# Two-bank PSUM tiles for the projections, with wider evacuations and SBUF re-budgeted to make room

A Trainium2 kernel in Tile, reviewed for correctness before it was run.

## The reference

~~~python
import jax, jax.numpy as jnp
from jax import lax
import numpy as np
D_MODEL = 1024
BATCH = 1
SEQ = 256
DEPTH = 2
CHUNK = 64
Q_BLOCK = 128
HEAD_DIM = 64
N_HEADS_FOX = 6
N_HEADS_SB = 5
N_HEADS_DSA = 5
W_FOX = N_HEADS_FOX * HEAD_DIM
W_SB = N_HEADS_SB * HEAD_DIM
W_DSA = N_HEADS_DSA * HEAD_DIM
KV_LATENT = 128
N_IDX_HEADS = 4
IDX_DIM = 64
TOPK_MAX = 256
ROPE_THETA = 500000.0
ROPE_DIM = HEAD_DIM // 4
D_FF = 2816
N_BRANCH = 3
EPS = 1e-6
D_IN = 3 * W_FOX + N_HEADS_FOX + 3 * W_SB + W_DSA + KV_LATENT + N_IDX_HEADS * IDX_DIM + IDX_DIM + N_IDX_HEADS + N_BRANCH * D_MODEL
kernel_name = "hybrid_fox_stickbreak_dsa_macaron"
def _in_sizes():
    return [W_FOX, W_FOX, W_FOX, N_HEADS_FOX,
            W_SB, W_SB, W_SB,
            W_DSA, KV_LATENT, N_IDX_HEADS * IDX_DIM, IDX_DIM, N_IDX_HEADS,
            N_BRANCH * D_MODEL]
def _split_points():
    pts, acc = [], 0
    for s in _in_sizes()[:-1]:
        acc += s
        pts.append(acc)
    return pts
def rmsnorm(x, g):
    xf = x.astype(jnp.float32)
    y = xf * lax.rsqrt(jnp.mean(xf * xf, axis=-1, keepdims=True) + EPS)
    return (y * g.astype(jnp.float32)).astype(x.dtype)
def swiglu(h, w_gu, w_down):
    g, u = jnp.split(h @ w_gu, 2, axis=-1)
    return (jax.nn.silu(g) * u) @ w_down
def rope_tables(seq):
    pos = jnp.arange(seq, dtype=jnp.float32)
    inv = ROPE_THETA ** (-jnp.arange(0, ROPE_DIM, 2, dtype=jnp.float32) / ROPE_DIM)
    ang = pos[:, None] * inv[None, :]
    return jnp.cos(ang), jnp.sin(ang)
def partial_rope(x, cos, sin):
    half = ROPE_DIM // 2
    x1 = x[..., :half].astype(jnp.float32)
    x2 = x[..., half:ROPE_DIM].astype(jnp.float32)
    c = cos[None, :, None, :]
    s = sin[None, :, None, :]
    r1 = (x1 * c - x2 * s).astype(x.dtype)
    r2 = (x2 * c + x1 * s).astype(x.dtype)
    return jnp.concatenate([r1, r2, x[..., ROPE_DIM:]], axis=-1)
def forgetting_attention(q, k, v, f_logit):
    B, S, H, Dh = q.shape
    scale = Dh ** -0.5
    c = jnp.cumsum(jax.nn.log_sigmoid(f_logit.astype(jnp.float32)), axis=1)
    c = c.transpose(0, 2, 1)
    outs = []
    for start in range(0, S, Q_BLOCK):
        end = start + Q_BLOCK
        s = jnp.einsum('bqhd,bkhd->bhqk', q[:, start:end], k[:, :end]).astype(jnp.float32) * scale
        bias = c[:, :, start:end, None] - c[:, :, None, :end]
        t_pos = jnp.arange(start, end)
        s_pos = jnp.arange(end)
        mask = s_pos[None, :] <= t_pos[:, None]
        p = jax.nn.softmax(jnp.where(mask, s + bias, -jnp.inf), axis=-1)
        outs.append(jnp.einsum('bhqk,bkhd->bqhd', p.astype(v.dtype), v[:, :end]))
    return jnp.concatenate(outs, axis=1)
def stick_breaking_attention(q, k, v):
    B, S, H, Dh = q.shape
    scale = Dh ** -0.5
    outs = []
    for start in range(0, S, Q_BLOCK):
        end = start + Q_BLOCK
        z = jnp.einsum('bqhd,bkhd->bhqk', q[:, start:end], k[:, :end]).astype(jnp.float32) * scale
        t_pos = jnp.arange(start, end)
        s_pos = jnp.arange(end)
        mask = s_pos[None, :] < t_pos[:, None]
        log_1m = jnp.where(mask, jax.nn.log_sigmoid(-z), 0.0)
        acc = lax.cumsum(log_1m, axis=3, reverse=True) - log_1m
        a = jnp.where(mask, jnp.exp(jax.nn.log_sigmoid(z) + acc), 0.0)
        outs.append(jnp.einsum('bhqk,bkhd->bqhd', a.astype(v.dtype), v[:, :end]))
    return jnp.concatenate(outs, axis=1)
def dsa_attention(q, k, v, iq, ik, iw):
    B, S, H, Dh = q.shape
    scale = Dh ** -0.5
    chunk_id = jnp.arange(S) // CHUNK
    topk = min(TOPK_MAX, S // 4)
    outs = []
    for start in range(0, S, Q_BLOCK):
        end = start + Q_BLOCK
        kk = min(topk, end)
        q_chunk = chunk_id[start:end]
        rel = jax.nn.relu(jnp.einsum('bqhd,bkd->bqhk', iq[:, start:end], ik[:, :end]).astype(jnp.float32))
        score = jnp.einsum('bqhk,bqh->bqk', rel, iw[:, start:end].astype(jnp.float32))
        admissible = chunk_id[None, :end] <= q_chunk[:, None]
        score = jnp.where(admissible[None], score, -jnp.inf)
        _, sel = lax.top_k(score, kk)
        valid = chunk_id[sel] <= q_chunk[None, :, None]
        k_sel = jax.vmap(lambda kb, ib: kb[ib])(k[:, :end], sel)
        v_sel = jax.vmap(lambda vb, ib: vb[ib])(v[:, :end], sel)
        s = jnp.einsum('bqhd,bqkd->bqhk', q[:, start:end], k_sel).astype(jnp.float32) * scale
        p = jax.nn.softmax(jnp.where(valid[:, :, None, :], s, -jnp.inf), axis=-1)
        outs.append(jnp.einsum('bqhk,bqkd->bqhd', p.astype(v.dtype), v_sel))
    return jnp.concatenate(outs, axis=1)
def hybrid_mixer(h, w_in, b_forget, g_kv, w_kv_up, g_idx_k, w_up_fox, w_up_sb, w_up_dsa, w_out, cos, sin):
    B, S, _ = h.shape
    (q_a, k_a, v_a, f_a, q_b, k_b, v_b, q_c, c_kv, q_i, k_i, w_i, gates) = jnp.split(h @ w_in, _split_points(), axis=-1)
    heads = lambda t, n: t.reshape(B, S, n, HEAD_DIM)
    y_a = forgetting_attention(heads(q_a, N_HEADS_FOX), heads(k_a, N_HEADS_FOX), heads(v_a, N_HEADS_FOX), f_a + b_forget)
    y_b = stick_breaking_attention(heads(q_b, N_HEADS_SB), heads(k_b, N_HEADS_SB), heads(v_b, N_HEADS_SB))
    k_c, v_c = jnp.split(rmsnorm(c_kv, g_kv) @ w_kv_up, 2, axis=-1)
    q_c = partial_rope(heads(q_c, N_HEADS_DSA), cos, sin)
    k_c = partial_rope(k_c[:, :, None, :], cos, sin)[:, :, 0]
    q_i = partial_rope(q_i.reshape(B, S, N_IDX_HEADS, IDX_DIM), cos, sin)
    k_i = partial_rope(rmsnorm(k_i, g_idx_k)[:, :, None, :], cos, sin)[:, :, 0]
    y_c = dsa_attention(q_c, k_c, v_c, q_i, k_i, w_i)
    g_a, g_b, g_c = jnp.split(jax.nn.sigmoid(gates), N_BRANCH, axis=-1)
    merged = (g_a * (y_a.reshape(B, S, W_FOX) @ w_up_fox)
              + g_b * (y_b.reshape(B, S, W_SB) @ w_up_sb)
              + g_c * (y_c.reshape(B, S, W_DSA) @ w_up_dsa))
    return merged @ w_out
def setup_inputs(seed: int = 0) -> dict:
    key = jax.random.key(seed)
    ks = jax.random.split(key, 20)
    f32 = jnp.float32
    nrm = lambda k, shape, fan_in: jax.random.normal(k, shape, f32) * (fan_in ** -0.5)
    gain = lambda k, shape: 1.0 + 0.02 * jax.random.normal(k, shape, f32)
    return {
        "x": jax.random.normal(ks[0], (BATCH, SEQ, D_MODEL), f32),
        "g_ffn1": gain(ks[1], (DEPTH, D_MODEL)),
        "w_ffn1_gu": nrm(ks[2], (DEPTH, D_MODEL, 2 * D_FF), D_MODEL),
        "w_ffn1_down": nrm(ks[3], (DEPTH, D_FF, D_MODEL), D_FF),
        "g_mix": gain(ks[4], (DEPTH, D_MODEL)),
        "w_in": nrm(ks[5], (DEPTH, D_MODEL, D_IN), D_MODEL),
        "b_forget": 2.0 + 0.5 * jax.random.normal(ks[6], (DEPTH, N_HEADS_FOX), f32),
        "g_kv_latent": gain(ks[7], (DEPTH, KV_LATENT)),
        "w_kv_up": nrm(ks[8], (DEPTH, KV_LATENT, 2 * HEAD_DIM), KV_LATENT),
        "g_idx_k": gain(ks[9], (DEPTH, IDX_DIM)),
        "w_up_fox": nrm(ks[10], (DEPTH, W_FOX, D_MODEL), W_FOX),
        "w_up_sb": nrm(ks[11], (DEPTH, W_SB, D_MODEL), W_SB),
        "w_up_dsa": nrm(ks[12], (DEPTH, W_DSA, D_MODEL), W_DSA),
        "w_out": nrm(ks[13], (DEPTH, D_MODEL, D_MODEL), D_MODEL),
        "g_ffn2": gain(ks[14], (DEPTH, D_MODEL)),
        "w_ffn2_gu": nrm(ks[15], (DEPTH, D_MODEL, 2 * D_FF), D_MODEL),
        "w_ffn2_down": nrm(ks[16], (DEPTH, D_FF, D_MODEL), D_FF),
        "g_final": gain(ks[17], (D_MODEL,)),
    }
def reference(x, g_ffn1, w_ffn1_gu, w_ffn1_down, g_mix, w_in, b_forget, g_kv_latent, w_kv_up, g_idx_k,
              w_up_fox, w_up_sb, w_up_dsa, w_out, g_ffn2, w_ffn2_gu, w_ffn2_down, g_final):
    cos, sin = rope_tables(x.shape[1])
    for l in range(DEPTH):
        x = x + 0.5 * swiglu(rmsnorm(x, g_ffn1[l]), w_ffn1_gu[l], w_ffn1_down[l])
        x = x + hybrid_mixer(rmsnorm(x, g_mix[l]), w_in[l], b_forget[l], g_kv_latent[l], w_kv_up[l], g_idx_k[l],
                             w_up_fox[l], w_up_sb[l], w_up_dsa[l], w_out[l], cos, sin)
        x = x + 0.5 * swiglu(rmsnorm(x, g_ffn2[l]), w_ffn2_gu[l], w_ffn2_down[l])
    return rmsnorm(x, g_final)
_drawn_inputs = setup_inputs
def setup_inputs(seed=0):
    import zlib
    import numpy as np
    out = dict(_drawn_inputs(seed))
    spreads = {}
    factors = {'g_ffn1': 2.717, 'g_kv_latent': 7.307, 'g_idx_k': 3.103, 'g_ffn2': 4.167, 'g_final': 2.881}
    for name, (base, spread) in spreads.items():
        noise = np.random.default_rng([zlib.crc32(name.encode()), seed]).standard_normal(out[name].shape)
        drawn = base * np.exp(spread * noise) if base else spread * noise
        out[name] = __import__('jax').numpy.asarray(drawn.astype(out[name].dtype))
    for name, factor in factors.items():
        out[name] = (out[name] * factor).astype(out[name].dtype)
    return out
~~~

## The kernel before

This version passed the check below.

Parts that the change does not touch are left out, as marked.

~~~python
from contextlib import ExitStack
import numpy as np
import concourse.bass as bass
import concourse.tile as tile
from concourse import mybir
from concourse._compat import with_exitstack
from concourse.masks import make_identity
F32 = mybir.dt.float32
F32R = mybir.dt.float32r
BF16 = mybir.dt.bfloat16
F16 = mybir.dt.float16
I32 = mybir.dt.int32
AF = mybir.ActivationFunctionType
ALU = mybir.AluOpType
AX = mybir.AxisListType
PSUM = bass.MemoryType.PSUM
P = 128
D = 1024
SEQ = 256
NT = SEQ // P
DEPTH = 2
DFF = 2816
HD = 64
HA, HB, HC = 6, 5, 5
WA, WB, WC = HA * HD, HB * HD, HC * HD
NIH = 4
CHUNK = 64
TOPK = 64
ROPE = 16
THETA = 500000.0
EPS = 1e-6
SCALE = HD ** -0.5
NEG = -1.0e30
TAKEN = -3.0e38
QA, KA, VA, FA = 0, 384, 768, 1152
QB, KB, VB = 1158, 1478, 1798
QC, CKV, QI, KI, WI, GATES = 2118, 2438, 2566, 2822, 2886, 2890
PQC, PCKV, PQI, PKI, PWI, PVA, PFA, PVB, PR = 0, 320, 448, 704, 768, 772, 1156, 1162, 1482
D_IN = GATES + 3 * D
NB = P
FF_CHUNKS = [(i * 512, 512) for i in range(4)] + [(2048, 384), (2432, 384)]
IN_GROUPS = [(QI, 324), (VA, 390), (QC, 448), (KA, 384), (QA, 384), (QB, 384), (QB + 384, 256), (VB, 320)]
SW, SX, SY, SM = 8192.0, 4.0, 16.0, 16.0
MS_MIN, MS_MAX, G_MIN, G_MAX, LOW_MIN = 2.0 ** -6, 2.0 ** 10, 2.0 ** -8, 8.0, 0.5
class Guard:
    def __init__(self, nc, pool, flag, n_weights, n_others, norms):
        self.nc, self.pool, self.flag = nc, pool, flag
        self.n, self.w, self.o, self.m = n_weights, 0, n_weights, 0
        self.sums = pool.tile([P, n_weights + n_others], F32, tag="sums", name="sums")
        self.ms = pool.tile([P, norms, NT], F32, tag="gms", name="gms")
# ... lines 51 to 61 left out
    def verdict(self, ident, ones, gains, ps):
# ... lines 63 to 66 left out
        ok = self.pool.tile([P, nt + 2 * k + 2 * 48 + 1], F32, tag="gok", name="gok")
# ... lines 68 to 88 left out
        low = self.pool.tile([P, 2], F32, tag="glow", name="glow")
# ... lines 90 to 95 left out
def tile_trunk(ctx, tc, io, out):
    pool = ctx.enter_context(tc.tile_pool(name="gp", bufs=1))
    flag = pool.tile([P, 2], I32, tag="flag", name="flag")
    trunk(tc, io, out, flag)
    bad = tc.nc.values_load(flag[:1, :1], min_val=0, max_val=1)
    with tc.If(bad != 0):
        trunk(tc, io, out, None)
@with_exitstack
def trunk(ctx, tc, io, out, flag):
    nc = tc.nc
    wide = flag is None
    DT = F32R if wide else F16
    sw, sx, sy, sm = (1.0,) * 4 if wide else (SW, SX, SY, SM)
    cp = ctx.enter_context(tc.tile_pool(name="cp", bufs=1))
    wp = ctx.enter_context(tc.tile_pool(name="wp", bufs=1))
    sp = ctx.enter_context(tc.tile_pool(name="sp", bufs=1))
    pp = ctx.enter_context(tc.tile_pool(name="pp", bufs=1, space=PSUM))
    guard = None if wide else Guard(nc, cp, flag, 256, 80, 3 * DEPTH)
    def behind(i, *firsts):
        for f in firsts:
            tc.add_manual_dep(i.ins, f.ins.name, mybir.DependencyInfo(
                mybir.DependencyClass.NoSync, mybir.DependencyReason.DATA), reason="issue order")
        return i
    def chain(first, *a, **k):
        return behind(nc.tensor.matmul(*a, **k), first)
    def mmt(name):
        return pp.tile([P, 512], F32, tag="mm", bufs=4, name=name)
    def tpt(name):
        return pp.tile([P, 512], F32, tag="tp", bufs=2, name=name)
    def att(name):
        return pp.tile([P, 512], F32, tag="at", bufs=2, name=name)
    def t512(name, dt=F32):
        return sp.tile([P, 512], dt, tag="t512", bufs=6, name=name)
    def small(shape, name, bufs=8, tag=None):
        return sp.tile(shape, F32, tag=tag or "sm%d" % int(np.prod(shape[1:])), bufs=bufs, name=name)
    def down_chunks(dn, l):
        if dn == "w_ffn2_down" and l == DEPTH - 1:
            return [(0, 512), (512, 256), (768, 256)]
        return [(0, 512), (512, 512)]
    chunks = []
    for l in range(DEPTH):
        def add(nm, r, c, n):
            chunks.append((nm, l, r, c, n))
        def add_ffn(gu, dn):
            for c, n in FF_CHUNKS:
                add(gu, D, c, n)
                add(gu, D, DFF + c, n)
            for c, n in down_chunks(dn, l):
                add(dn, DFF, c, n)
        add_ffn("w_ffn1_gu", "w_ffn1_down")
        for c, n in IN_GROUPS:
            add("w_in", D, c, n)
        for i in range(6):
            add("w_in", D, GATES + i * 512, 512)
        for h in range(2):
            add("w_up_fox", WA, h * 512, 512)
            add("w_up_sb", WB, h * 512, 512)
            add("w_up_dsa", WC, h * 512, 512)
        for h in range(2):
            add("w_out", D, h * 512, 512)
        add_ffn("w_ffn2_gu", "w_ffn2_down")
    RAW, PIECE = 2048, 1024 if wide else 2048
    RAW_BUFS, HL_BUFS = (4, 6) if wide else (4, 7)
    raws, pieces, chunk_pieces = [], [], []
    for ci, (nm, l, r, c, n) in enumerate(chunks):
        nk = -(-r // P)
        rk = 4 if n > 256 else 8
        pk = rk // 2 if wide else rk
        cuts = [0, 1, 2, 3, 4, 6, 8] if ci == 0 else [0, 2, 4, 8] if ci == 1 else list(range(0, nk, rk)) + [nk]
        lst = []
        for k0, k1 in zip(cuts, cuts[1:]):
            ks = list(range(k0, k1))
            raws.append((ci, ks))
            for i in range(0, len(ks), pk):
                sub = ks[i:i + pk]
                lst.append(len(pieces))
                pieces.append((len(raws) - 1, i, len(sub), r // P if r % P else None, sub))
        chunk_pieces.append(lst)
        if ci == 0:
            cuts0 = len(raws)
    raw_dma = []
    state = {"raw": 0, "piece": 0, "chunk": 0}
    raw_tiles, hl_tiles = {}, {}
    def emit_raw():
        i = state["raw"]
        ci, ks = raws[i]
        nm, l, r, c, n = chunks[ci]
        src = io[nm][l]
        if ci == 0:
            if i == 0:
                raw_tiles["first"] = sp.tile([P, D // P, n], F32, tag="bigA", name="raw_first")
            t = raw_tiles["first"].rearrange("p k n -> p (k n)")[:, ks[0] * n:]
        else:
            t = wp.tile([P, RAW], F32, tag="raw", bufs=RAW_BUFS, name=f"raw{i}")
# ... lines 190 to 192 left out
        if nf:
            d = nc.sync.dma_start(t[:, :nf, :], src[r0:r0 + nf * P, c:c + n].rearrange("(k p) n -> p k n", p=P))
        if nf < len(ks):
            for p0 in (0, HD):
                d = nc.sync.dma_start(t[p0:p0 + HD, nf, :], src[r0 + nf * P:r, c:c + n])
        raw_tiles[i] = t
        raw_dma.append(d)
        state["raw"] += 1
    def plain(v):
        return v.bitcast(F32) if wide else v
    def split(hv, lv, src, scale, note):
        a = nc.scalar.activation(hv, src, AF.Copy, scale=scale)
        more = {} if note is None else {"accum_out": note}
        return a, nc.vector.scalar_tensor_tensor(lv, src, scale, plain(hv), op0=ALU.mult, op1=ALU.subtract, **more)
    def note():
        return guard and guard.other()
    def emit_piece():
# ... lines 210 to 215 left out
        hi = wp.tile([P, PIECE], DT, tag="whi", bufs=HL_BUFS, name=f"whi{i}")
        lo = wp.tile([P, PIECE], DT, tag="wlo", bufs=HL_BUFS, name=f"wlo{i}")
# ... lines 218 to 256 left out
    def project_T(nm, l, c, n, rhs, banks, ready=None):
# ... lines 258 to 262 left out
        for pi in plist:
            advance(pi)
            wh, wl = hl_tiles[pi]
            for j, k in enumerate(pieces[pi][4]):
# ... lines 267 to 269 left out
                for b in range(nb):
                    o = banks[b // 2][:, b % 2 * SEQ:(b % 2 + 1) * SEQ]
                    h, w = (v[:, j, b * P:(b + 1) * P] for v in (wh, wl))
                    ops = [(h, xh), (w, xh)] if half else [(h, xh), (h, xl), (w, xh)]
                    end = k == lastk and (b % 2 == 1 or b == nb - 1)
                    for q, (u, v) in enumerate(ops):
                        m = nc.tensor.matmul(o, u, v[:, k, :], start=(k == 0 and q == 0 and b % 2 == 0),
                                             stop=(end and q == len(ops) - 1))
                        if k == 0 and b % 2:
                            behind(m, first[b // 2])
                        elif q == 0 and k == 0:
                            first[b // 2] = m
                if (j + 1) % every(n) == 0 or j + 1 == len(pieces[pi][4]):
                    state["last"] = m
                    background()
    def every(n):
        return 2 if n > 256 else 4
    def banks_of(n, nm):
        return [mmt(f"{nm}_{i}") for i in range((n // P + 1) // 2)]
    def widths(n):
        return [(i, 2 * i, min(2, n // P - 2 * i)) for i in range((n // P + 1) // 2)]
    def pair(t, w):
        return t[:, :w * SEQ].rearrange("p (j c) -> p j c", j=w)
    def project(nm, l, c, n, lhs, outs, ready=None, rowwise=False):
        plist = next_chunk(nm, l, c, n)
# ... lines 295 to 304 left out
        if rowwise:
            for t in range(NT):
                for pi in plist:
                    advance(pi if t == 0 else plist[-1])
                    for j, k in enumerate(pieces[pi][4]):
                        product(pi, j, k, t)
# ... lines 311 to 320 left out
                    product(pi, j, k, t)
                if (j + 1) % every(n) == 0 or j + 1 == len(pieces[pi][4]):
                    background()
    x = sp.tile([P, NT, D], F32, tag="y", name="x0")
    xT = cp.tile([P, D // P, SEQ], F32, tag="xT", name="xT")
    xv = io["x"][0].rearrange("(t p) d -> p t d", p=P)
    grow0 = cp.tile([16, P], F32, tag="grow0", name="grow0")
    grow1 = cp.tile([34, P], F32, tag="grow1", name="grow1")
    gT = cp.tile([P, 50], F32, tag="gT", name="gT")
    nc.scalar.dma_start(grow0, io["g_ffn1"].rearrange("l (k p) -> (l k) p", p=P))
    table0 = nc.scalar.preload_act_table_set("natural_log_exp_and_others")
    for t in range(NT):
        nc.sync.dma_start(x[:, t, :512], xv[:, t, :512])
    emit_raw()
    emit_raw()
    nc.sync.dma_start(x[:, :, 512:], xv[:, :, 512:])
    ident = cp.tile([P, P], F32, tag="ident", name="ident")
    make_identity(nc, ident)
    def gains(rows, c, n):
        ps = tpt(f"gps{c}")
        nc.tensor.transpose(ps[:, :n], rows, ident[:n, :n])
        m = min(n, 32)
        nc.vector.tensor_scalar(gT[:, c:c + m], ps[:, :m], sx, None, op0=ALU.mult)
        if n > m:
            nc.vector.tensor_copy(gT[:, c + m:c + n], ps[:, m:n])
    def warm_up(n, *first):
        ps = mmt("warm")
        for i in range(n):
            behind(nc.tensor.matmul(ps[:, :P], ident, ident, start=True, stop=True), *first)
    warm_up(5)
    gains(grow0, 0, 16)
    mhalf = cp.tile([P, NT], F32, tag="mhalf", name="mhalf")
    nc.gpsimd.memset(mhalf, -0.5)
    negones = cp.tile([P, P], F32, tag="negones", name="negones")
    nc.gpsimd.memset(negones, -1.0)
    ones = cp.tile([P, P], F32, tag="ones", name="ones")
    nc.gpsimd.memset(ones, 1.0)
    negur = cp.tile([P, P], F32R, tag="negur", name="negur")
    fr = cp.tile([P, NT, NB], F32, tag="fr", name="fr")
    nc.gpsimd.memset(fr, 0.0)
    identb = cp.tile([P, P], BF16, tag="identb", name="identb")
    nc.gpsimd.tensor_copy(identb, ident)
    def const(nm, shape, dt=F32):
        t = cp.tile(shape, dt, tag="c_" + nm, name="c_" + nm)
        return t, io[nm]
    late = []
    mask_a, mask_b, tri, negu, fsel, rope_c, rope_s = (
        late.append(const(nm, shape, dt)) or late[-1][0] for nm, shape, dt in (
            ("mask_a", [P, P], BF16), ("mask_b", [P, 2 * P], BF16), ("tri", [P, 2, SEQ], F32), ("negu", [P, P], F32),
            ("fsel", [NB, 17], F32), ("rope_c", [P, NT, ROPE], F32), ("rope_s", [P, NT, ROPE], F32)))
    bfor = cp.tile([P, DEPTH, HA], F32, tag="bfor", name="bfor")
    gidx = cp.tile([P, DEPTH, HD], F32, tag="gidx", name="gidx")
    wkv = cp.tile([P, DEPTH, P], F32, tag="wkv", name="wkv")
    late += [(bfor, io["b_forget"].rearrange("l h -> (l h)").partition_broadcast(P)),
             (gidx, io["g_idx_k"].rearrange("l h -> (l h)").partition_broadcast(P)),
             (wkv, io["w_kv_up"].rearrange("l k n -> k l n")),
             (grow1[:16, :], io["g_mix"].rearrange("l (k p) -> (l k) p", p=P)),
             (grow1[16:32, :], io["g_ffn2"].rearrange("l (k p) -> (l k) p", p=P)),
             (grow1[32:34, :], io["g_kv_latent"])]
    def load_late():
        for i in range(8):
            yield
        for t, src in late:
            behind(nc.sync.dma_start(t, src), raw_dma[-1])
            yield
        yield
        gains(grow1, 16, 34)
        nc.scalar.copy(negur, negu)
    def power(dst, src):
        nc.gpsimd.tensor_tensor(dst, src, mhalf[:, :src.shape[-1]], op=ALU.pow)
    def split_r(hv, lv, src):
        a = nc.scalar.activation(hv, src, AF.Copy)
        return a, nc.vector.tensor_tensor(lv, src, hv.bitcast(F32), op=ALU.subtract)
    def square(src, acc, nm):
        return nc.scalar.activation(t512("sq" + nm)[:, :src.shape[-1]], src, AF.Square, accum_out=acc)
    class Norm:
        def __init__(self, gcol, nm):
            self.nm, self.gcol, self.rstd, self.R = nm, gcol, None, None
        def tiles(self):
            self.hi = sp.tile([P, D // P, SEQ], DT, tag="xThi", name="xThi" + self.nm)
            self.lo = sp.tile([P, D // P, SEQ], DT, tag="xTlo", name="xTlo" + self.nm)
        def parts(self, k, src):
            g = gT[:, self.gcol + k:self.gcol + k + 1]
            return (nc.scalar.activation(self.hi[:, k, :], src, AF.Copy, scale=g),
                    nc.vector.scalar_tensor_tensor(self.lo[:, k, :], src, g, plain(self.hi[:, k, :]),
                                                   op0=ALU.mult, op1=ALU.subtract))
        def half(self, h, add):
            if h == 0:
                self.tiles()
                self.acc = sp.tile([P, 512], F32, tag="ikT", name="acc" + self.nm)
            with tc.high_priority():
                for k in range(4 * h, 4 * h + 4):
                    if k % 2 == 0:
                        add(k // 2 % 2)
                    self.parts(k, xT[:, k, :])
            for i in range(2):
                sq = t512(f"sq{self.nm}_{h}{i}")
                nc.scalar.activation(pair(sq, 2), xT[:, 4 * h + 2 * i:4 * h + 2 * i + 2, :], AF.Square)
                if h == i == 0:
                    self.first = sq
                else:
                    nc.vector.tensor_tensor(self.acc, self.first, sq, op=ALU.add)
                    self.first = self.acc
            if h:
                self.task = Task(self.stats())
        def stats(self):
            for _ in range(3):
# ... lines 428 to 443 left out
        def scales(self, ms):
# ... lines 445 to 448 left out
            dg = sp.tile([P, NT, P], F32, tag="kcT", name="dg" + self.nm)
# ... lines 450 to 455 left out
            R = sp.tile([P, SEQ], F32, tag="R", bufs=2, name="R" + self.nm)
# ... lines 457 to 460 left out
        def need(self, rows):
            while self.R is None and (rows or self.rstd is None):
                self.task.step()
        def by_row(self, w):
            self.need(True)
            return self.R[:, None, :].to_broadcast([P, w, SEQ])
    class FirstNorm(Norm):
        def __init__(self, gcol, nm):
# ... lines 469 to 472 left out
            self.ss = sp.tile([P, NT, 2], F32, tag="ss", name="ss" + self.nm)
        def block(self, k):
# ... lines 475 to 486 left out
            if j:
                self.copies.append((k, pair(self.ps[q], 2)))
            return r
        def begin(self, ks=range(4)):
            for k in ks:
                for r in (self.block(k), state["piece"] < HL_BUFS and emit_piece()):
                    for i, j in zip(r or (), self.last):
                        behind(i, j)
                    self.last = r or self.last
            if k == 3:
                self.squares(0)
                state["hold"] = state["piece"]
            else:
                self.last = self.copy(0), self.last[1]
                self.task = Task(self.stats())
        def squares(self, h):
            for t in range(NT):
                i = behind(square(x[:, t, h * 512:(h + 1) * 512], self.ss[:, t, h:h + 1], f"{self.nm}_{h}{t}"),
                           self.last[0])
                self.last = i, self.last[1]
        def copy(self, h):
            for k, v in self.copies[2 * h:2 * h + 2]:
                i = behind(nc.scalar.copy(xT[:, k - 1:k + 1, :], v), self.last[0])
            return i
        def ready(self, k):
            if k == 3 and state.pop("hold", None):
                self.begin(range(4, 8))
        def stats(self):
# ... lines 515 to 522 left out
            yield from self.scales(ms)
    last_silu = {}
    def ffn(l, gu, dn, norm, nxt):
        ah = sp.tile([P, DFF // P, SEQ], DT, tag="bigA", name=f"ah{gu}{l}")
        al = sp.tile([P, DFF // P, SEQ], DT, tag="bigB", name=f"al{gu}{l}")
        done = {}
        def parts(s, c, n):
            for (i, j, w), st in zip(widths(n), s):
                j += c // P
                split(ah[:, j:j + w, :], al[:, j:j + w, :], pair(st, w), 1.0 / (sw * sx), note())
                yield
        for c, n in FF_CHUNKS:
            nm = f"{gu}{l}_{c}"
            g = banks_of(n, "g" + nm)
            project_T(gu, l, c, n, (norm.hi, norm.lo), g, norm.ready)
            s = []
            def gate(k):
                if s or (norm.R is None and k < 6):
                    return
                for i, _, w in widths(n):
                    st = t512(f"s{i}{nm}")
                    nc.vector.tensor_tensor(pair(st, w), pair(g[i], w), norm.by_row(w), op=ALU.mult)
                    last_silu["i"] = nc.scalar.activation(st[:, :w * SEQ], st[:, :w * SEQ], AF.Silu)
                    s.append(st)
            u = banks_of(n, "u" + nm)
            project_T(gu, l, DFF + c, n, (norm.hi, norm.lo), u, gate)
            for i, _, w in widths(n):
                nc.vector.tensor_tensor(s[i][:, :w * SEQ], u[i][:, :w * SEQ], s[i][:, :w * SEQ], op=ALU.mult)
            done[c // P] = Task(parts(s, c, n))
        def ready(k):
            if k in done:
                done[k].finish()
        def add_T(b0, w, d, R):
            tmp = t512(f"dr{b0}{dn}{l}")
            nc.vector.scalar_tensor_tensor(pair(tmp, w), pair(d, w), 0.5 * sx, R, op0=ALU.mult, op1=ALU.mult)
            nc.vector.tensor_tensor(xT[:, b0:b0 + w, :], xT[:, b0:b0 + w, :], pair(tmp, w), op=ALU.add)
        if nxt is not None:
            for c, n in down_chunks(dn, l):
                d = banks_of(n, f"d{c}{dn}{l}")
                project_T(dn, l, c, n, (ah, al), d, ready)
                nxt.half(c // 512, lambda i: add_T(c // P + 2 * i, 2, d[i], norm.by_row(2)))
            return
        half = small([P, NT], "half", 1, "half")
        nc.vector.tensor_scalar(half, norm.rstd, 0.5 * sx, None, op0=ALU.mult)
        xn["task"].finish()
        for c, n in down_chunks(dn, l):
            d = [mmt(f"d{t}{c}{dn}{l}") for t in range(NT)]
            def residual(t):
                xs = xn["x"][:, t, c:c + n]
                nc.vector.scalar_tensor_tensor(xs, d[t][:, :n], half[:, t:t + 1], xs, op0=ALU.mult, op1=ALU.add)
            if c == 768:
                if not wide:
                    advance(len(pieces) - 1)
                    Task(guard.verdict(ident, ones, gT[:, :48], tpt("verdict")))
                def ready(t):
                    residual(t)
                    finish_rows(t, c, n)
                project(dn, l, c, n, (ah, al), d, ready, rowwise=True)
                continue
            project(dn, l, c, n, (ah, al), d, ready)
            for t in range(NT):
                residual(t)
            Task(finish_part(c, n))
    xn = {}
    def by_token():
        xn["x"] = y = sp.tile([P, NT, D], F32, tag="y", name="x1")
# ... lines 589 to 596 left out
    def finish_part(c, n):
        if c == 0:
            fin["ss"] = sp.tile([P, NT, 3], F32, tag="fss", name="fss")
            fin["ms"] = sp.tile([P, NT], F32, tag="fms", name="fms")
            fin["g"] = sp.tile([P, D], F32, tag="xThi", name="gfin")
            nc.sync.dma_start(fin["g"], io["g_final"].partition_broadcast(P))
        i = c // 512
        for t in range(NT):
# ... lines 605 to 610 left out
    def finish_rows(t, c, n):
# ... lines 612 to 614 left out
        sq = fin["ss"][:, t, 2:3]
        nc.vector.scalar_tensor_tensor(t512(f"fin{t}2")[:, :n], xn["x"][:, t, c:c + n], 1.0, xn["x"][:, t, c:c + n],
                                       op0=ALU.mult, op1=ALU.mult, accum_out=sq)
        ms = small([P, 1], f"fms{t}")
# ... lines 619 to 621 left out
        nc.scalar.activation(xn["x"][:, t, :512], xn["x"][:, t, :512], AF.Copy, scale=r)
        nc.sync.dma_start(ov[:, t, :512], xn["x"][:, t, :512])
        nc.vector.scalar_tensor_tensor(xn["x"][:, t, c:], xn["x"][:, t, c:], r, fin["g"][:, c:], op0=ALU.mult, op1=ALU.mult)
        nc.vector.tensor_scalar(xn["x"][:, t, 512:c], xn["x"][:, t, 512:c], r, None, op0=ALU.mult)
        nc.scalar.dma_start(ov[:, t, 512:], xn["x"][:, t, 512:])
    def rope(v, nh, nm):
        c = rope_c[:, :, None, :].to_broadcast([P, NT, nh, ROPE])
        H = ROPE // 2
        s0 = rope_s[:, :, None, :H].to_broadcast([P, NT, nh, H])
        s1 = rope_s[:, :, None, H:].to_broadcast([P, NT, nh, H])
        ta, tb = (sp.tile([P, NT * HC * ROPE], F32, tag=k, name=k + nm)[:, :NT * nh * ROPE].rearrange(
            "p (t h d) -> p t h d", t=NT, h=nh) for k in ("ra", "rb"))
# ... lines 634 to 637 left out
    SPANS, BANK = ((0, P), (P, 3 * P)), ((0, P), (SEQ, 2 * SEQ))
    def mixer(l, norm, nxt):
        L = str(l)
        both = sp.tile([P, NT * PR + 11 * SEQ], F32, tag="bigB", name="pr" + L)
        pr = both[:, :NT * PR].rearrange("p (t c) -> p t c", t=NT)
        qk = both[:, NT * PR:].rearrange("p (j c) -> p j c", j=11)
        gt = sp.tile([P, 24, SEQ], F32, tag="bigA", name="gt" + L)
        X = {}
        table = behind(nc.scalar.preload_act_table_set("natural_log_exp_and_others"), last_silu["i"])
        exps = []
        def act(*a, **k):
            exps.append(behind(nc.scalar.activation(*a, **k), table))
        def group(c, n, parts):
            ps = [mmt(f"in{c}_{t}_{l}") for t in range(NT)]
            project("w_in", l, c, n, (norm.hi, norm.lo), ps)
            norm.need(False)
            if "rs8" not in X:
                X["rs8"] = small([P, NT], "rs8" + L, 2, "rs8")
                nc.vector.tensor_scalar(X["rs8"], norm.rstd, SCALE, None, op0=ALU.mult)
            for t in range(NT):
                for o, m, eighth, to in parts:
                    sc = (X["rs8"] if eighth else norm.rstd)[:, t:t + 1]
                    nc.scalar.activation(pr[:, t, to:to + m], ps[t][:, o:o + m], AF.Copy, scale=sc)
        def group_T(c, n):
            ps = banks_of(n, f"in{c}_{l}")
            project_T("w_in", l, c, n, (norm.hi, norm.lo), ps)
            return ps
        def scaled(dst, src, R, eighth):
            if eighth:
                nc.vector.scalar_tensor_tensor(dst, src, SCALE, R, op0=ALU.mult, op1=ALU.mult)
            else:
                nc.vector.tensor_tensor(dst, src, R, op=ALU.mult)
        def halves(ps, r, nm):
            T = sp.tile([P, 512], F32R, tag="qT", bufs=4, name="T" + nm)
# ... lines 672 to 675 left out
        def operands(st, mv, nm):
            T = sp.tile([P, 512], F32R, tag="qT", bufs=4, name="T" + nm)
            W = sp.tile([P, SEQ], F32R, tag="qW", bufs=4, name="W" + nm)
            M = T[:, SEQ:]
            r, q = st[1], mv[1]
            up, dn, of = (slice(i, i + HD) for i in (r, HD - r, q))
            s, m = qk[up, st[0], :], qk[of, mv[0], :]
            nc.scalar.activation(T[up, :SEQ], s, AF.Copy)
            nc.vector.tensor_tensor(T[dn, :SEQ], s, T[up, :SEQ].bitcast(F32), op=ALU.subtract)
            nc.scalar.activation(M[up], m, AF.Copy)
            nc.scalar.activation(W[dn], m, AF.Copy)
            lead = (M if q == r else W)[of].bitcast(F32)
            nc.vector.tensor_tensor(M[dn], m, lead, op=ALU.subtract)
            nc.vector.tensor_tensor(W[up], m, lead, op=ALU.subtract)
            return T, M, W
        def key_halves(src, key):
# ... lines 692 to 694 left out
            K = sp.tile([P, 2, SEQ], F32R, tag=key, name=key + L)
# ... lines 696 to 719 left out
        def indexer():
            rope(pr[:, :, PQI:PQI + NIH * HD].rearrange("p t (h d) -> p t h d", h=NIH), NIH, "qi" + L)
            rk = row_norm(pr[:, :, PKI:PKI + HD], HD, "ki" + L)
            kin = sp.tile([P, NT, HD], F32, tag="kin", name="kin" + L)
# ... lines 724 to 729 left out
            M, W = key_halves(kin, "ikT")
            yield
            sc = sp.tile([P, 3 * P], F32, tag="isc", name="isc" + L)
# ... lines 733 to 760 left out
            X["pen"] = sp.tile([P, 3 * P], BF16, tag="pen", name="pen" + L)
            nc.vector.tensor_scalar(X["pen"], sc, -2.0e38, NEG, op0=ALU.is_gt, op1=ALU.mult)
        def latent():
# ... lines 764 to 772 left out
            X["kvc"] = kvc = sp.tile([P, NT, 2, HD], F32, tag="kvc", name="kvc" + L)
# ... lines 774 to 784 left out
        def forget():
# ... lines 786 to 801 left out
            c1 = sp.tile([NB, SEQ], BF16, tag="c1", name="c1" + L)
            c2 = sp.tile([NB, SEQ], BF16, tag="c2", name="c2" + L)
            c3 = sp.tile([NB, SEQ], BF16, tag="c3", name="c3" + L)
# ... lines 805 to 812 left out
            X["kb"] = sp.tile([NB, SEQ], BF16, tag="kb", name="kb" + L)
            nc.vector.tensor_scalar(X["kb"], c1, fsel[:, 3:4], fsel[:, 4:5], op0=ALU.mult, op1=ALU.add)
            X["qb"] = sp.tile([NB, HA, SEQ], BF16, tag="qb", name="qb" + L)
# ... lines 816 to 896 left out
        def stick_heads(heads, nm):
# ... lines 898 to 904 left out
            for h, (T, M, W) in zip(heads, ops):
                s = att(f"s{nm}{h}")
                first = scores(s, T, M, W, False)
                chain(first, s[:, P:3 * P], identb, mask_b, start=False, stop=True)
                ev = t512(f"e{nm}{h}")[:, :3 * P]
                act(ev, s[:, :3 * P], AF.Abs)
                act(ev, ev, AF.Exp, scale=-1.0)
                act(ev, ev, AF.Ln, bias=1.0)
                spl = t512(f"l{nm}{h}")[:, :3 * P]
                nc.vector.scalar_tensor_tensor(spl, s[:, :3 * P], 0.0, ev, op0=ALU.max, op1=ALU.add)
                nc.vector.scalar_tensor_tensor(ev, s[:, :3 * P], 0.0, ev, op0=ALU.min, op1=ALU.subtract)
                sh, sl = (sp.tile([P, 512], F32R, tag="qT", bufs=4, name=f"{k}{nm}{h}")[:, :3 * P] for k in "hl")
                split_r(sh, sl, spl)
                mid.append((ev, spl, sh, sl))
            yield
            yield
            for h, (ev, spl, sh, sl) in zip(heads, mid):
                s = att(f"c{nm}{h}")
                first = nc.tensor.matmul(s[:, 0:3 * P], negur, sh, start=True, stop=False)
# ... lines 924 to 933 left out
        def new_yT(b):
            if "y" not in X:
                X["y"] = sp.tile([P, 18 * SEQ], DT, tag="y", name="y" + L).rearrange("p (b j c) -> p b j c", b=6, j=3)
            yT[b] = [X["y"][:, 2 * b + i] for i in range(2)]
        group(*IN_GROUPS[0], [(0, 324, False, PQI)])
        t_idx = Task(indexer(), True)
        group(*IN_GROUPS[1], [(0, WA + HA, False, PVA)])
        t_f = Task(forget(), True)
        group(*IN_GROUPS[2], [(0, WC, True, PQC), (WC, P, False, PCKV)])
        t_lat = Task(latent(), True)
        norm.need(True)
        for g, at, eighth in ((3, 3, False), (4, 0, True)):
            ps = group_T(*IN_GROUPS[g])
            for i, j, w in widths(WA):
                scaled(qk[:, at + j:at + j + w, :], pair(ps[i], w), norm.by_row(w), eighth)
        for i, hs in enumerate(pairs(HA)):
            Task(later(fox_heads(hs, f"a{l}"), 3 * (i == 1)))
        for hs in pairs(HC):
            Task(dsa_heads(hs, f"c{l}"))
        ps = group_T(*IN_GROUPS[5])
        for t in range(NT):
            to, of = (slice(i * P, (i + 1) * P) for i in (1 - t, t))
            scaled(qk[:, 6:8, to], pair(ps[0], 2)[:, :, of], norm.by_row(2)[:, :, of], True)
            scaled(qk[:HD, 8, to], ps[1][:HD, of], norm.R[:HD, of], True)
        scaled(qk[HD:, 8, :], ps[1][HD:, :SEQ], norm.R[HD:, :], False)
        ps = group_T(*IN_GROUPS[6])
        scaled(qk[:, 9:11, :], pair(ps[0], 2), norm.by_row(2), False)
        group(*IN_GROUPS[7], [(0, WB, False, PVB)])
        for hs in pairs(HB):
            Task(stick_heads(hs, f"b{l}"))
        for i in range(6):
            ps = banks_of(512, f"gt{i}_{l}")
            project_T("w_in", l, GATES + i * 512, 512, (norm.hi, norm.lo), ps)
            for j, b, w in widths(512):
                scaled(gt[:, 4 * i + b:4 * i + b + w, :], pair(ps[j], w), norm.by_row(w), False)
        for t in list(tasks):
            t.finish()
        sig0 = None
        for h in range(2):
            for b in range(3):
                for i in range(2):
                    k = 8 * b + 4 * h + 2 * i
                    v = gt[:, k:k + 2, :]
                    i = behind(nc.scalar.activation(v, v, AF.Sigmoid), *(exps if sig0 is None else [sig0]))
                    sig0 = sig0 or i
        mT = sp.tile([P, 2, D // P, SEQ], DT, tag="bigB", name="mT" + L)
        mh, ml = mT[:, 0], mT[:, 1]
        for h in range(2):
            for b, nm in enumerate(("w_up_fox", "w_up_sb", "w_up_dsa")):
                ps = banks_of(512, f"up{b}{h}_{l}")
                project_T(nm, l, h * 512, 512, yT[b], ps)
                with tc.high_priority():
                    for i in range(2):
                        k = 4 * h + 2 * i
                        v, v0 = gt[:, 8 * b + k:8 * b + k + 2, :], gt[:, k:k + 2, :]
                        nc.vector.scalar_tensor_tensor(v, pair(ps[i], 2), 1.0 / (sw * sy), v,
                                                       op0=ALU.mult, op1=ALU.mult)
                        if b:
                            nc.vector.tensor_tensor(v0, v0, v, op=ALU.add)
                        if b == 2:
                            split(mh[:, k:k + 2, :], ml[:, k:k + 2, :], v0, sm, note())
        for h in range(2):
            ps = banks_of(512, f"o{h}_{l}")
            project_T("w_out", l, h * 512, 512, (mh, ml), ps)
            def add(i):
                xs = xT[:, 4 * h + 2 * i:4 * h + 2 * i + 2, :]
                nc.vector.scalar_tensor_tensor(xs, pair(ps[i], 2), 1.0 / (sw * sm), xs, op0=ALU.mult, op1=ALU.add)
            nxt.half(h, add)
    norm = FirstNorm(0, "f1_0")
    norm.begin()
    Task(load_late())
    for l in range(DEPTH):
        n1 = Norm(16 + 8 * l, f"mx_{l}")
        ffn(l, "w_ffn1_gu", "w_ffn1_down", norm, n1)
        n2 = Norm(32 + 8 * l, f"f2_{l}")
        mixer(l, n1, n2)
        norm = Norm(8 * (l + 1), f"f1_{l + 1}") if l + 1 < DEPTH else None
        if norm is None:
            xn["task"] = Task(later(by_token(), 6))
        ffn(l, "w_ffn2_gu", "w_ffn2_down", n2, norm)
def _constants():
    import ml_dtypes
    bf = ml_dtypes.bfloat16
    i = np.arange(P)
    mask_a = np.where(i[None, :] > i[:, None], np.float32(NEG), np.float32(0.0))
    mask_b = np.where(i[:, None] >= i[None, :], np.float32(NEG), np.float32(0.0))
    t = np.arange(SEQ)
    tri = np.stack([(i[:, None] + a * P <= t[None, :]) for a in range(NT)], 1).astype(np.float32)
    negu = -(i[:, None] > i[None, :]).astype(np.float32)
    fsel = np.zeros((NB, 17), np.float32)
    for part in range(3):
        for h in range(HA):
            k, q = part * HA + h, 32 + part * HA + h
            fsel[k, part] = fsel[q, part] = 1.0
            fsel[k, 3] = -1.0
            fsel[q, 4] = 1.0
            fsel[q, 5 + h] = 1.0
            fsel[k, 11 + h] = 1.0
    inv = np.float32(THETA) ** (-np.arange(0, ROPE, 2, dtype=np.float32) / np.float32(ROPE))
    ang = np.arange(SEQ, dtype=np.float32)[:, None] * inv[None, :].astype(np.float32)
    c, s = np.cos(ang), np.sin(ang)
    lay = lambda a: np.ascontiguousarray(a.reshape(NT, P, ROPE).transpose(1, 0, 2).astype(np.float32))
    return {
        "mask_a": mask_a.astype(bf), "mask_b": np.concatenate([mask_b, mask_b], 1).astype(bf),
        "tri": tri, "negu": negu, "fsel": fsel,
        "rope_c": lay(np.concatenate([c, c], 1)), "rope_s": lay(np.concatenate([-s, s], 1)),
    }
_INS = ["x", "g_ffn1", "w_ffn1_gu", "w_ffn1_down", "g_mix", "w_in", "b_forget", "g_kv_latent", "w_kv_up", "g_idx_k",
        "w_up_fox", "w_up_sb", "w_up_dsa", "w_out", "g_ffn2", "w_ffn2_gu", "w_ffn2_down", "g_final"]
def kernel(**inputs):
# ... lines 1044 to 1049 left out
    for name, a in data.items():
        arrays[f"in_{name}_dram"] = a
        io[name] = nc.dram_tensor(f"in_{name}_dram", a.shape, mybir.dt.from_np(a.dtype), kind="ExternalInput").ap()
    out = nc.dram_tensor("out_0_dram", (1, SEQ, D), F32, kind="ExternalOutput").ap()
# ... lines 1054 to 1058 left out
~~~

## The change

The projection accumulators become two-bank PSUM tiles, so that one VectorE or ScalarE instruction can evacuate up to four 256-column blocks instead of two. This cuts the number of instructions in the FFN gate, the gate projections, the QK groups and the up-projections. The SiLU intermediates move to a 1024-wide tag with two slots. The space comes from staging `grow0`, `grow1` and `negu` in temporary `t512` slots and from one fewer weight-piece buffer in the wide fallback.

~~~diff
--- before.py
+++ after.py
@@ -118,9 +118,9 @@
         return i
     def chain(first, *a, **k):
         return behind(nc.tensor.matmul(*a, **k), first)
     def mmt(name):
-        return pp.tile([P, 512], F32, tag="mm", bufs=4, name=name)
+        return pp.tile([P, 2, 512], F32, tag="mm", bufs=2, name=name)
     def tpt(name):
         return pp.tile([P, 512], F32, tag="tp", bufs=2, name=name)
     def att(name):
         return pp.tile([P, 512], F32, tag="at", bufs=2, name=name)
@@ -154,9 +154,9 @@
         for h in range(2):
             add("w_out", D, h * 512, 512)
         add_ffn("w_ffn2_gu", "w_ffn2_down")
     RAW, PIECE = 2048, 1024 if wide else 2048
-    RAW_BUFS, HL_BUFS = (4, 6) if wide else (4, 7)
+    RAW_BUFS, HL_BUFS = (4, 5) if wide else (4, 7)
     raws, pieces, chunk_pieces = [], [], []
     for ci, (nm, l, r, c, n) in enumerate(chunks):
         nk = -(-r // P)
         rk = 4 if n > 256 else 8
@@ -284,9 +284,12 @@
                     background()
     def every(n):
         return 2 if n > 256 else 4
     def banks_of(n, nm):
-        return [mmt(f"{nm}_{i}") for i in range((n // P + 1) // 2)]
+        t = mmt(nm)
+        return [t[:, i, :] for i in range((n // P + 1) // 2)], t.rearrange("p a c -> p (a c)")[:, :n // P * SEQ]
+    def blocks_of(v):
+        return v.rearrange("p (j c) -> p j c", c=SEQ)
     def widths(n):
         return [(i, 2 * i, min(2, n // P - 2 * i)) for i in range((n // P + 1) // 2)]
     def pair(t, w):
         return t[:, :w * SEQ].rearrange("p (j c) -> p j c", j=w)
@@ -323,10 +326,9 @@
                     background()
     x = sp.tile([P, NT, D], F32, tag="y", name="x0")
     xT = cp.tile([P, D // P, SEQ], F32, tag="xT", name="xT")
     xv = io["x"][0].rearrange("(t p) d -> p t d", p=P)
-    grow0 = cp.tile([16, P], F32, tag="grow0", name="grow0")
-    grow1 = cp.tile([34, P], F32, tag="grow1", name="grow1")
+    grow0 = t512("grow0")[:16, :P]
     gT = cp.tile([P, 50], F32, tag="gT", name="gT")
     nc.scalar.dma_start(grow0, io["g_ffn1"].rearrange("l (k p) -> (l k) p", p=P))
     table0 = nc.scalar.preload_act_table_set("natural_log_exp_and_others")
     for t in range(NT):
@@ -343,9 +345,9 @@
         nc.vector.tensor_scalar(gT[:, c:c + m], ps[:, :m], sx, None, op0=ALU.mult)
         if n > m:
             nc.vector.tensor_copy(gT[:, c + m:c + n], ps[:, m:n])
     def warm_up(n, *first):
-        ps = mmt("warm")
+        ps = mmt("warm")[:, 0, :]
         for i in range(n):
             behind(nc.tensor.matmul(ps[:, :P], ident, ident, start=True, stop=True), *first)
     warm_up(5)
     gains(grow0, 0, 16)
@@ -363,27 +365,30 @@
     def const(nm, shape, dt=F32):
         t = cp.tile(shape, dt, tag="c_" + nm, name="c_" + nm)
         return t, io[nm]
     late = []
-    mask_a, mask_b, tri, negu, fsel, rope_c, rope_s = (
+    mask_a, mask_b, tri, fsel, rope_c, rope_s = (
         late.append(const(nm, shape, dt)) or late[-1][0] for nm, shape, dt in (
-            ("mask_a", [P, P], BF16), ("mask_b", [P, 2 * P], BF16), ("tri", [P, 2, SEQ], F32), ("negu", [P, P], F32),
+            ("mask_a", [P, P], BF16), ("mask_b", [P, 2 * P], BF16), ("tri", [P, 2, SEQ], F32),
             ("fsel", [NB, 17], F32), ("rope_c", [P, NT, ROPE], F32), ("rope_s", [P, NT, ROPE], F32)))
     bfor = cp.tile([P, DEPTH, HA], F32, tag="bfor", name="bfor")
     gidx = cp.tile([P, DEPTH, HD], F32, tag="gidx", name="gidx")
     wkv = cp.tile([P, DEPTH, P], F32, tag="wkv", name="wkv")
     late += [(bfor, io["b_forget"].rearrange("l h -> (l h)").partition_broadcast(P)),
              (gidx, io["g_idx_k"].rearrange("l h -> (l h)").partition_broadcast(P)),
-             (wkv, io["w_kv_up"].rearrange("l k n -> k l n")),
-             (grow1[:16, :], io["g_mix"].rearrange("l (k p) -> (l k) p", p=P)),
-             (grow1[16:32, :], io["g_ffn2"].rearrange("l (k p) -> (l k) p", p=P)),
-             (grow1[32:34, :], io["g_kv_latent"])]
+             (wkv, io["w_kv_up"].rearrange("l k n -> k l n"))]
+    grow_at = ((0, "g_mix", 16), (16, "g_ffn2", 16), (32, "g_kv_latent", 2))
     def load_late():
         for i in range(8):
             yield
         for t, src in late:
             behind(nc.sync.dma_start(t, src), raw_dma[-1])
             yield
+        grow1, negu = t512("grow1")[:34, :P], t512("negu")[:, :P]
+        for r, nm, n in grow_at:
+            behind(nc.sync.dma_start(grow1[r:r + n, :], io[nm].rearrange("l (k p) -> (l k) p", p=P)), raw_dma[-1])
+        behind(nc.sync.dma_start(negu, io["negu"]), raw_dma[-1])
+        yield
         yield
         gains(grow1, 16, 34)
         nc.scalar.copy(negur, negu)
     def power(dst, src):
@@ -526,30 +531,27 @@
         ah = sp.tile([P, DFF // P, SEQ], DT, tag="bigA", name=f"ah{gu}{l}")
         al = sp.tile([P, DFF // P, SEQ], DT, tag="bigB", name=f"al{gu}{l}")
         done = {}
         def parts(s, c, n):
-            for (i, j, w), st in zip(widths(n), s):
-                j += c // P
-                split(ah[:, j:j + w, :], al[:, j:j + w, :], pair(st, w), 1.0 / (sw * sx), note())
-                yield
+            j, w = c // P, n // P
+            split(ah[:, j:j + w, :], al[:, j:j + w, :], blocks_of(s), 1.0 / (sw * sx), note())
+            yield
         for c, n in FF_CHUNKS:
             nm = f"{gu}{l}_{c}"
-            g = banks_of(n, "g" + nm)
+            g, gv = banks_of(n, "g" + nm)
             project_T(gu, l, c, n, (norm.hi, norm.lo), g, norm.ready)
             s = []
             def gate(k):
                 if s or (norm.R is None and k < 6):
                     return
-                for i, _, w in widths(n):
-                    st = t512(f"s{i}{nm}")
-                    nc.vector.tensor_tensor(pair(st, w), pair(g[i], w), norm.by_row(w), op=ALU.mult)
-                    last_silu["i"] = nc.scalar.activation(st[:, :w * SEQ], st[:, :w * SEQ], AF.Silu)
-                    s.append(st)
-            u = banks_of(n, "u" + nm)
+                st = sp.tile([P, 1024], F32, tag="s1024", bufs=2, name="s" + nm)[:, :n // P * SEQ]
+                nc.vector.tensor_tensor(blocks_of(st), blocks_of(gv), norm.by_row(n // P), op=ALU.mult)
+                last_silu["i"] = nc.scalar.activation(st, st, AF.Silu)
+                s.append(st)
+            u, uv = banks_of(n, "u" + nm)
             project_T(gu, l, DFF + c, n, (norm.hi, norm.lo), u, gate)
-            for i, _, w in widths(n):
-                nc.vector.tensor_tensor(s[i][:, :w * SEQ], u[i][:, :w * SEQ], s[i][:, :w * SEQ], op=ALU.mult)
-            done[c // P] = Task(parts(s, c, n))
+            nc.vector.tensor_tensor(s[0], uv, s[0], op=ALU.mult)
+            done[c // P] = Task(parts(s[0], c, n))
         def ready(k):
             if k in done:
                 done[k].finish()
         def add_T(b0, w, d, R):
@@ -557,17 +559,18 @@
             nc.vector.scalar_tensor_tensor(pair(tmp, w), pair(d, w), 0.5 * sx, R, op0=ALU.mult, op1=ALU.mult)
             nc.vector.tensor_tensor(xT[:, b0:b0 + w, :], xT[:, b0:b0 + w, :], pair(tmp, w), op=ALU.add)
         if nxt is not None:
             for c, n in down_chunks(dn, l):
-                d = banks_of(n, f"d{c}{dn}{l}")
+                d, _ = banks_of(n, f"d{c}{dn}{l}")
                 project_T(dn, l, c, n, (ah, al), d, ready)
                 nxt.half(c // 512, lambda i: add_T(c // P + 2 * i, 2, d[i], norm.by_row(2)))
             return
         half = small([P, NT], "half", 1, "half")
         nc.vector.tensor_scalar(half, norm.rstd, 0.5 * sx, None, op0=ALU.mult)
         xn["task"].finish()
         for c, n in down_chunks(dn, l):
-            d = [mmt(f"d{t}{c}{dn}{l}") for t in range(NT)]
+            d = mmt(f"d{c}{dn}{l}")
+            d = [d[:, t, :] for t in range(NT)]
             def residual(t):
                 xs = xn["x"][:, t, c:c + n]
                 nc.vector.scalar_tensor_tensor(xs, d[t][:, :n], half[:, t:t + 1], xs, op0=ALU.mult, op1=ALU.add)
             if c == 768:
@@ -647,9 +650,10 @@
         exps = []
         def act(*a, **k):
             exps.append(behind(nc.scalar.activation(*a, **k), table))
         def group(c, n, parts):
-            ps = [mmt(f"in{c}_{t}_{l}") for t in range(NT)]
+            ps = mmt(f"in{c}_{l}")
+            ps = [ps[:, t, :] for t in range(NT)]
             project("w_in", l, c, n, (norm.hi, norm.lo), ps)
             norm.need(False)
             if "rs8" not in X:
                 X["rs8"] = small([P, NT], "rs8" + L, 2, "rs8")
@@ -658,11 +662,11 @@
                 for o, m, eighth, to in parts:
                     sc = (X["rs8"] if eighth else norm.rstd)[:, t:t + 1]
                     nc.scalar.activation(pr[:, t, to:to + m], ps[t][:, o:o + m], AF.Copy, scale=sc)
         def group_T(c, n):
-            ps = banks_of(n, f"in{c}_{l}")
+            ps, v = banks_of(n, f"in{c}_{l}")
             project_T("w_in", l, c, n, (norm.hi, norm.lo), ps)
-            return ps
+            return ps, blocks_of(v)
         def scaled(dst, src, R, eighth):
             if eighth:
                 nc.vector.scalar_tensor_tensor(dst, src, SCALE, R, op0=ALU.mult, op1=ALU.mult)
             else:
@@ -942,31 +946,29 @@
         group(*IN_GROUPS[2], [(0, WC, True, PQC), (WC, P, False, PCKV)])
         t_lat = Task(latent(), True)
         norm.need(True)
         for g, at, eighth in ((3, 3, False), (4, 0, True)):
-            ps = group_T(*IN_GROUPS[g])
-            for i, j, w in widths(WA):
-                scaled(qk[:, at + j:at + j + w, :], pair(ps[i], w), norm.by_row(w), eighth)
+            _, v = group_T(*IN_GROUPS[g])
+            scaled(qk[:, at:at + 3, :], v, norm.by_row(3), eighth)
         for i, hs in enumerate(pairs(HA)):
             Task(later(fox_heads(hs, f"a{l}"), 3 * (i == 1)))
         for hs in pairs(HC):
             Task(dsa_heads(hs, f"c{l}"))
-        ps = group_T(*IN_GROUPS[5])
+        ps, _ = group_T(*IN_GROUPS[5])
         for t in range(NT):
             to, of = (slice(i * P, (i + 1) * P) for i in (1 - t, t))
             scaled(qk[:, 6:8, to], pair(ps[0], 2)[:, :, of], norm.by_row(2)[:, :, of], True)
             scaled(qk[:HD, 8, to], ps[1][:HD, of], norm.R[:HD, of], True)
         scaled(qk[HD:, 8, :], ps[1][HD:, :SEQ], norm.R[HD:, :], False)
-        ps = group_T(*IN_GROUPS[6])
-        scaled(qk[:, 9:11, :], pair(ps[0], 2), norm.by_row(2), False)
+        _, v = group_T(*IN_GROUPS[6])
+        scaled(qk[:, 9:11, :], v, norm.by_row(2), False)
         group(*IN_GROUPS[7], [(0, WB, False, PVB)])
         for hs in pairs(HB):
             Task(stick_heads(hs, f"b{l}"))
         for i in range(6):
-            ps = banks_of(512, f"gt{i}_{l}")
+            ps, v = banks_of(512, f"gt{i}_{l}")
             project_T("w_in", l, GATES + i * 512, 512, (norm.hi, norm.lo), ps)
-            for j, b, w in widths(512):
-                scaled(gt[:, 4 * i + b:4 * i + b + w, :], pair(ps[j], w), norm.by_row(w), False)
+            scaled(gt[:, 4 * i:4 * i + 4, :], blocks_of(v), norm.by_row(4), False)
         for t in list(tasks):
             t.finish()
         sig0 = None
         for h in range(2):
@@ -979,22 +981,22 @@
         mT = sp.tile([P, 2, D // P, SEQ], DT, tag="bigB", name="mT" + L)
         mh, ml = mT[:, 0], mT[:, 1]
         for h in range(2):
             for b, nm in enumerate(("w_up_fox", "w_up_sb", "w_up_dsa")):
-                ps = banks_of(512, f"up{b}{h}_{l}")
+                ps, pv = banks_of(512, f"up{b}{h}_{l}")
                 project_T(nm, l, h * 512, 512, yT[b], ps)
                 with tc.high_priority():
-                    for i in range(2):
-                        k = 4 * h + 2 * i
-                        v, v0 = gt[:, 8 * b + k:8 * b + k + 2, :], gt[:, k:k + 2, :]
-                        nc.vector.scalar_tensor_tensor(v, pair(ps[i], 2), 1.0 / (sw * sy), v,
-                                                       op0=ALU.mult, op1=ALU.mult)
+                    for i in range(2 if b == 2 else 1):
+                        k, w = (4 * h + 2 * i, 2) if b == 2 else (4 * h, 4)
+                        v, v0 = gt[:, 8 * b + k:8 * b + k + w, :], gt[:, k:k + w, :]
+                        u = blocks_of(pv)[:, 2 * i:2 * i + w, :]
+                        nc.vector.scalar_tensor_tensor(v, u, 1.0 / (sw * sy), v, op0=ALU.mult, op1=ALU.mult)
                         if b:
                             nc.vector.tensor_tensor(v0, v0, v, op=ALU.add)
                         if b == 2:
                             split(mh[:, k:k + 2, :], ml[:, k:k + 2, :], v0, sm, note())
         for h in range(2):
-            ps = banks_of(512, f"o{h}_{l}")
+            ps, _ = banks_of(512, f"o{h}_{l}")
             project_T("w_out", l, h * 512, 512, (mh, ml), ps)
             def add(i):
                 xs = xT[:, 4 * h + 2 * i:4 * h + 2 * i + 2, :]
                 nc.vector.scalar_tensor_tensor(xs, pair(ps[i], 2), 1.0 / (sw * sm), xs, op0=ALU.mult, op1=ALU.add)
~~~

## The check

The check is the build for the chip, then a run in the instruction-level simulator with its race detector on. The run must end, and the outputs must be finite and agree with the reference within bounds. The ways it can end:

A. it passes
B. a data race: two accesses to the same memory (SBUF, PSUM or DRAM) that nothing orders, a PSUM bank conflict among them
C. a semaphore race: a wait that different increments can meet, or an increment or clear that is not ordered with a wait and can change what the wait sees
D. deadlock or hang: instructions wait on each other for ever, whether the build finds the cycle, the simulator stops, or the run times out
E. NaN or inf turns up in an output or on the way
F. wrong values: finite, but they differ from the reference by more than the check allows
G. a read of memory that was never written or still holds another tile's data, or an access out of bounds
H. the build refuses the kernel: no space, an operand or instruction that the hardware rules do not allow, or a check of the builder such as low-precision accumulation
I. the chip stops the program with an error

## The review, before the run

**PSUM budget.** `mm` is now 2 slots of `[P, 2, 512]` fp32, which is 4 KiB per partition each, or 4 banks. `tp` takes 2 banks and `at` takes 2, so all 8 are used, as before. Each matmul output is at most 512 fp32 wide and stays in one bank, because `banks_of` returns `t[:, i, :]`.

**Accumulation bits.** `start=(k == 0 and q == 0 and b % 2 == 0)` still opens each bank once. `behind(m, first[b // 2])` orders the odd block after it. Per the Trainium skill's PSUM page, a start clears only its own 2 KiB bank, so the sibling bank of the same tile is untouched.

**Flat views.** For n=384, blocks 0 and 1 fill bank 0, and block 2 occupies flat columns 512..767. `[:, :n // P * SEQ]` gives 768 columns, all written. For n=512 it gives 1024. The skill's advanced-details page allows one instruction to read several PSUM banks.

**`mm` slot liveness.**
- In the FFN, `g` holds one slot and `u` the other. `gate` reads `g` during `u`'s projection, by k=6 at the latest, so the next `g` can get its slot.
- `group` and the final down chunks put both token tiles in one slot.
- No visible site needs three. `FirstNorm.ps` is hidden. It keeps four banks until `copy(0)`, so it probably uses `tp` and `at`. An unconverted `mmt` there would fail at the build.

**Index mapping.**
- `qk[:, at:at + 3, :]` matches 3 blocks.
- `gt[:, 4 * i:4 * i + 4, :]` matches 4 blocks.
- In the up-projection, `b` 0 and 1 use one 4-block operation. `b == 2` uses two 2-block operations with `blocks_of(pv)[:, 2 * i:2 * i + w, :]`, so `split` still sees pairs.

All of these equal the old coverage, and the arithmetic per element is unchanged.

**`s1024`, 2 slots.** The third chunk's gate may wait for the first chunk's `split`. That split needs only `s`, `ah` and `al`, none of which wait for the third chunk. `done[k].finish()` still emits it before the down projection reads that k.

**Staged constants.** Only `grow0[:16, :P]`, `grow1[:34, :P]` and `negu[:, :P]` are written, and exactly those are read. The three row ranges 0–16, 16–32 and 32–34 cover `grow1`. `load_late` ends earlier than before, so the gains and `negur` are ready for the mixer.

**Guard notes.** FFN notes fall from 12 to 6 per call. The narrow weight pieces count to roughly 223–231 against 256 columns, so the guard already tolerates unfilled columns. Fewer `other()` notes should be safe.

**SBUF.** The wide path changes by +8 KiB (`s1024`), −8 KiB (`HL_BUFS` 6 to 5 at 2×4 KiB) and −1.5 KiB. It therefore shrinks. The narrow path grows by 6.5 KiB. By the visible tiles it ends within about 1 KiB of the old wide path, which fitted. It is close.

**Least trusted: wide `HL_BUFS = 5` with `rowwise=True`.** The last chunk (768, 256) has 22 k-blocks and `rk = 8`, `pk = 4`. That gives pieces of 4, 4, 4, 4, 4 and 2, so six. The row-wise loop runs all six for t=0 and then all six again for t=1. In program order all six are live against five slots, where six used to fit exactly.

Piece 5 must wait for piece 0's release, which needs the t=1 products on piece 0. Those write `d[:, 1, :]`, another bank of a tile already placed. They read a piece already present and need nothing from piece 5. The scheduler may issue them while the t=0 tail is blocked, which frees piece 0. A cycle appears only if the hidden `product` orders t=1 behind t=0, and nothing visible suggests it does.

**First chunk, wide.** It also has six pieces. `begin` caps its chained emission with `state["piece"] < HL_BUFS`, so the issue-order chain never includes a piece without a free slot.

**Races.** All reuse goes through Tile. Row-wise reads of `d[0]` and writes of `d[1]` are in different banks.

Chances: A 0.62, B 0.03, C 0.01, D 0.15, E 0.01, F 0.03, G 0.03, H 0.11, I 0.01

Forecast: A

## The result

The version deadlocked.

~~~text
DeadlockException: Deadlock detected!
Tile whi430_26502 (needed by I-26504, InstActivation from kernel.py::204) is waiting for a slot of tag 'whi' of pool 'wp' (bufs=5); all of that tag's slots are held by whi425_26380, whi426_26409, whi427_26437, whi428_26465, whi429_26484.
If the tiles on a line above must be live at the same time, raise bufs= for their tag or give some of them another tag.
  line 1056, in kernel: with tile.TileContext(nc) as tc:
~~~

## The repair

A later version passed the same check. Against the failing version:

~~~diff
--- before.py
+++ after.py
@@ -149,19 +149,19 @@
             add("w_in", D, GATES + i * 512, 512)
         for h in range(2):
             add("w_up_fox", WA, h * 512, 512)
             add("w_up_sb", WB, h * 512, 512)
             add("w_up_dsa", WC, h * 512, 512)
         for h in range(2):
             add("w_out", D, h * 512, 512)
         add_ffn("w_ffn2_gu", "w_ffn2_down")
     RAW, PIECE = 2048, 1024 if wide else 2048
-    RAW_BUFS, HL_BUFS = (4, 5) if wide else (4, 7)
+    RAW_BUFS, HL_BUFS = (3, 6) if wide else (4, 7)
     raws, pieces, chunk_pieces = [], [], []
     for ci, (nm, l, r, c, n) in enumerate(chunks):
         nk = -(-r // P)
         rk = 4 if n > 256 else 8
         pk = rk // 2 if wide else rk
         cuts = [0, 1, 2, 3, 4, 6, 8] if ci == 0 else [0, 2, 4, 8] if ci == 1 else list(range(0, nk, rk)) + [nk]
         lst = []
         for k0, k1 in zip(cuts, cuts[1:]):
             ks = list(range(k0, k1))
~~~

## Why

**Which path.** The message says `bufs=5`. Only the fallback has that count, from `RAW_BUFS, HL_BUFS = (4, 5) if wide else (4, 7)`. The fallback is traced unconditionally as the body of `with tc.If(bad != 0):`, so it must build even when no input would take it.

**Which pieces.** The wide cutting rules give the following counts.
- Layer 0 has 50 + 22 pieces for the first FFN, 30 + 24 for `w_in`, 12 for the up-projections, 8 for `w_out` and 48 + 22 for the second FFN. That is 216.
- Layer 1 has 48 + 22, 54, 12, 8 and 48 + 11 + 6 + 6, which is 215.
- The total is 431, so the pieces are numbered 0 to 430.

The last chunk is `w_ffn2_down` at (768, 256). It has 22 k-blocks, `rk = 8` and `pk = 4`, so it is cut 4, 4, 4, 4, 4, 2. Those six pieces are 425 to 430. The line that sets `i` in `name=f"whi{i}"` is left out. Read as the piece number, it matches the message exactly: `whi430` is the waiter, and the five holders are the other five pieces of the same chunk.

**Code order.** The row-wise branch of `project` runs `for t in range(NT):` outside `for pi in plist:`. The t=0 pass reads pieces 425 to 430 and calls `advance(pi)` for each. The t=1 pass then reads all six again.

The waiter is the `nc.scalar.activation(hv, src, AF.Copy, scale=scale)` in `split`, which is line 204 counted from the printed line markers. It is the first write of `whi430` and is due no later than the last `advance` of t=0. The final readers of the holders are the t=1 products, which all come after it.

A tile is released only after all its accessors. `whi425` is therefore released only by a t=1 product, and in code order that product stands behind the t=0 products that need `whi430`. Taken in code order, six tiles must be live at once, and there are five slots.

**Why only here.** `project_T` reads each piece in one pass and then drops it, and the printed part of the other branch of `project` looks the same, so five slots can serve even the 11-piece chunks. The old value of 6 fitted this one chunk exactly. The narrow path cuts the chunk into three pieces against seven slots.

**The repair.** `(3, 6)` restores six slots for `whi` and `wlo`, one for each piece of the row-wise chunk. This cures the cause, because the whole chunk can be resident before t=1 begins. The change from 4 to 3 raw buffers does not touch the cycle. It gives back 8 KiB, a raw slot being 2048 fp32. One more `whi` and `wlo` pair costs 2 × 4 KiB, so the total equals the failing version's. Whether `(4, 6)` would fit was not run.

**Not settled.** On data alone, the first t=1 product needs nothing from piece 430. The evidence does not show what kept it back. It may be an edge in `product`, which is left out, the scheduler's order on TensorE, or tracking on the now shared two-bank `d` tile. The repair keeps the shared `d` and passes, so sharing alone does not block a build with six slots. Its part at five slots was not run.

## On a chip

The build stops at `with tile.TileContext(nc) as tc:`, so no program exists to do harm on a chip, in the narrow path either. Issued by hand in the same order with five buffers, the refill of the sixth piece would wait for matmuls queued behind its own readers, and the engines would hang. That rests on the order in the code and was not run.

## The review in hindsight

The review found the right place and the right numbers: "In program order all six are live against five slots, where six used to fit exactly." It then let the fault go: "The scheduler may issue them while the t=0 tail is blocked, which frees piece 0. A cycle appears only if the hidden `product` orders t=1 behind t=0, and nothing visible suggests it does."

That assumed later matmuls would overtake blocked ones on TensorE and rescue a shortage. No printed line supports the assumption. With `product` left out, the absence of an edge could not be established, so the suspicion stayed open and should have decided the forecast.

The visible code pointed to residency. `advance(pi if t == 0 else plist[-1])` asks, in code order, for every piece before the t=1 pass. With `for t in range(NT):` outermost, no piece sees its last reader until all six have been asked for. D was given 0.15 and A was forecast.

## What to carry to other kernels

When a change lowers a `bufs` count, list every loop that goes through the same tiles more than once. Taken in code order, such a loop needs at least as many slots as there are tiles first written before the first of them meets its last reader. Do this for each build variant, since a fallback under a runtime `If` must also build. If the count only works when later instructions overtake blocked ones, treat it as a deadlock until a line of code or a run shows otherwise.
